# A change to a kernel

A Trainium2 kernel in Tile for eight cores. Each change is traced through the code before it is run; then its result is given, and at the end why.

## The inputs

From the reference program:

~~~python
D_MODEL = 1024
BATCH = 1
SEQ = 256
DEPTH = 1
D_MIX = 2 * D_MODEL
EPS = 1e-6
NEG_INF = -1e30
ATT_WIDTH = D_MIX // 4
ATT_HEAD_DIM = 64
ATT_HEADS = ATT_WIDTH // ATT_HEAD_DIM
MOBA_BLOCK = 256
MOBA_TOPK = 3
MOBA_Q_CHUNK = 32
SSM_WIDTH = D_MIX // 2
SSM_HEAD_DIM = 64
SSM_HEADS = SSM_WIDTH // SSM_HEAD_DIM
SSM_GROUPS = 2
SSM_STATE = 128
SSM_CONV = 4
SSM_CHUNK = 128
SSM_CONV_DIM = SSM_WIDTH + 2 * SSM_GROUPS * SSM_STATE
MLSTM_WIDTH = D_MIX // 4
MLSTM_HEAD_DIM = 128
MLSTM_HEADS = MLSTM_WIDTH // MLSTM_HEAD_DIM
MLSTM_CONV = 4
MLSTM_CHUNK = 128
FFN_HIDDEN = 11 * D_MODEL // 4
FFN_CONV = 3
PROJ_SIZES = (ATT_WIDTH, ATT_WIDTH, ATT_WIDTH,
              SSM_WIDTH, SSM_CONV_DIM, SSM_HEADS,
              2 * MLSTM_WIDTH, MLSTM_WIDTH, MLSTM_WIDTH,
              MLSTM_HEADS, MLSTM_HEADS)
P_IN = sum(PROJ_SIZES)
kernel_name = "hybrid_moba_ssd_mlstm_convglu"
~~~

The reference program's inputs, by name, type and shape, before any split over the cores:

~~~text
x: bfloat16 [1, 256, 1024]
norm1_w: bfloat16 [1, 1024]
w_in: bfloat16 [1, 1024, 6168]
q_norm_w: bfloat16 [1, 64]
k_norm_w: bfloat16 [1, 64]
ssm_conv_w: bfloat16 [1, 4, 1536]
ssm_conv_b: bfloat16 [1, 1536]
ssm_dt_bias: bfloat16 [1, 16]
ssm_a_log: bfloat16 [1, 16]
ssm_d: bfloat16 [1, 16]
ssm_norm_w: bfloat16 [1, 1024]
mlstm_conv_w: bfloat16 [1, 4, 1024]
mlstm_conv_b: bfloat16 [1, 1024]
mlstm_i_bias: bfloat16 [1, 4]
mlstm_f_bias: bfloat16 [1, 4]
mlstm_norm_w: bfloat16 [1, 512]
w_out: bfloat16 [1, 2048, 1024]
norm2_w: bfloat16 [1, 1024]
ffn_w_up: bfloat16 [1, 1024, 5632]
ffn_conv_w: bfloat16 [1, 3, 2816]
ffn_conv_b: bfloat16 [1, 2816]
ffn_w_down: bfloat16 [1, 2816, 1024]
~~~

## The kernel

This version passes the check below.

~~~python
from concourse import mybir
import concourse.bass as bass
import ml_dtypes
import numpy as np
from concourse.masks import make_identity
from concourse.replica_groups import get_cc_xor_peer_info
BF = mybir.dt.bfloat16
F32 = mybir.dt.float32
ALU = mybir.AluOpType
ACT = mybir.ActivationFunctionType
AX = mybir.AxisListType
ALL = ("core_a", "core_b", "hbm")
RG = [list(range(8))]
EPS = 1e-6
NEG = -1e30
FW = [128, 128, 96]
FO = [0, 128, 256]
def input_shard_spec():
    return {
        "ssm_d": (None, ALL),
        "norm2_w": (None, ALL),
        "ssm_dt_bias": (None, ALL),
        "ssm_a_log": (None, ALL),
        "mlstm_norm_w": (None, ALL),
        "w_out": (None, None, ALL),
        "ffn_w_down": (None, None, ALL),
        "ffn_conv_w": (None, None, ALL),
        "ffn_conv_b": (None, ALL),
    }
NR = 40
def _sel_table():
    t = np.zeros((8, NR, 15), np.float32)
    for c in range(8):
        for b, i in enumerate([c, 4 * (c % 2) + c // 2, c]):
            for j in range(5):
                t[c, 8 * j + i, 5 * b + j] = 0.5
    return t.astype(ml_dtypes.bfloat16)
def kernel(tc, ins, outs):
    nc = tc.nc
    with (
        tc.sbuf_pool(name="c", bufs=1) as cp,
        tc.sbuf_pool(name="w", bufs=1) as wp,
        tc.psum_pool(name="ps", bufs=8) as pp,
        tc.manual_schedule(),
    ):
        _body(tc, nc, ins, outs, cp, wp, pp)
def _body(tc, nc, ins, outs, cp, wp, pp):
    V, S, P, T, Y = nc.vector, nc.scalar, nc.gpsimd, nc.tensor, nc.sync
    out = outs[0]
    def ps(shape, dt=F32):
        return pp.tile(shape, dt, tag="ps", name="ps")
    def sb(name, shape, dt=F32):
        return cp.tile(shape, dt, name=name)
    def mm(o, l, r, st, sp):
        T.matmul(o, l, r, start=st, stop=sp)
    x = sb("x", [128, 2, 1024], BF)
    xv = ins["x"][0].rearrange("(a p) d -> p a d", p=128)
    w_in = ins["w_in"][0].rearrange("(k p) c -> p k c", p=128)
    S.preload_act_table_set("natural_log_exp_and_others")
    Y.dma_start(out=x[:, 0, :], in_=xv[:, 0, :])
    rown = sb("rown", [8, 128], BF)
    S.dma_start(out=rown[:], in_=ins["norm1_w"][0].rearrange("(k p) -> k p", p=128))
    S.dma_start(out=x[:, 1, :], in_=xv[:, 1, :])
    pid = Y.partition_id()
    rowsq = sb("rowsq", [NR, 128], BF)
    rowsc = sb("rowsc", [NR, 64], BF)
    rowsx = sb("rowsx", [NR, 128], BF)
    onesb = sb("onesb", [128, 128], BF)
    V.memset(onesb[:], 1.0)
    zrow = sb("zrow", [128, 256], BF)
    V.memset(zrow[:], 0.0)
    rowsb = sb("rowsb", [19, 128], BF)
    V.memset(rowsb[:], 0.0)
    wg = wp.tile([128, 8, 24], BF, name="wg")
    S.dma_start(out=wg[:, :, 0:16], in_=w_in[:, :, 4096:4112])
    S.dma_start(out=wg[:, :, 16:24], in_=w_in[:, :, 6160:6168])
    grd = sb("grd", [1, 2], BF)
    ident = sb("ident", [128, 128], BF)
    P.affine_select(out=ident[:], in_=onesb[:], compare_op=ALU.is_equal, fill=0.0, base=0,
                    pattern=[[1, 128]], channel_multiplier=-1)
    tri = sb("tri", [128, 2, 128], BF)
    V.memset(tri[:], 1.0)
    epst = sb("epst", [128, 1])
    V.memset(epst[:], EPS)
    pidV = V.partition_id()
    mhV = pidV // 2
    pidT = T.partition_id()
    grT, mqT = pidT // 4, (pidT // 2) * 2
    scw, scb = ins["ssm_conv_w"][0], ins["ssm_conv_b"][0]
    grow = sb("grow", [1, 12], BF)
    for nm, c0, w in (("ssm_dt_bias", 0, 2), ("ssm_a_log", 2, 2), ("mlstm_i_bias", 4, 4), ("mlstm_f_bias", 8, 4)):
        P.dma_start(out=grow[:, c0:c0 + w], in_=ins[nm][:, :])
    P.dma_start(out=rowsq[0:32, :], in_=ins["mlstm_conv_w"][0].rearrange("j (b p) -> (j b) p", p=128))
    P.dma_start(out=rowsq[32:40, :], in_=ins["mlstm_conv_b"][0].rearrange("(b p) -> b p", p=128))
    P.dma_start(out=rowsc[0:32, :], in_=scw[:, 1024:1536].rearrange("j (b p) -> j b p", p=64))
    P.dma_start(out=rowsc[32:40, :], in_=scb[1024:1536].rearrange("(b p) -> b p", p=64))
    P.affine_select(out=tri[:, 0, :], in_=tri[:, 0, :], compare_op=ALU.is_ge, fill=0.0, base=0,
                    pattern=[[1, 128]], channel_multiplier=-1)
    masku = sb("masku", [128, 128], BF)
    P.affine_select(out=masku[:], in_=zrow[:, 0:128], compare_op=ALU.is_ge, fill=NEG, base=0,
                    pattern=[[-1, 128]], channel_multiplier=1)
    ntri = sb("ntri", [128, 2, 128], BF)
    pre = sb("pre", [128, 3, 260], BF)
    P.memset(pre[:, :, 0:3], 0.0)
    mhalf = sb("mhalf", [128, 4])
    P.memset(mhalf[:], -0.5)
    P.dma_start(out=rowsx[0:32, :], in_=scw[:, 0:1024].rearrange("j (b p) -> j b p", p=128))
    P.dma_start(out=rowsx[32:40, :], in_=scb[0:1024].rearrange("(b p) -> b p", p=128))
    def wl(name, *parts):
        t = wp.tile([128, 8, sum(w for _, w in parts)], BF, name=name)
        o = 0
        for off, w in parts:
            Y.dma_start(out=t[:, :, o:o + w], in_=w_in[:, :, bass.ds(off, w)])
            o += w
        return t
    sel_d = nc.inline_tensor(_sel_table(), name="selt")
    selt = sb("selt", [NR, 15], BF)
    mh = pid // 2
    wqk = wl("wqk", (4112 + 512 * (pid % 2) + 128 * mh, 128))
    Y.dma_start(out=selt[:], in_=sel_d[bass.ds(pid, 1), :, :].rearrange("o r c -> (o r) c"))
    wbo = wl("wbo", (3584 + 64 * pid, 64), (5648 + 64 * pid, 64))
    wt = wl("wt", (64 * pid, 64), (64 * pid + 512, 64), (64 * pid + 1024, 64))
    wxs = wl("wxs", (2560 + 128 * pid, 128))
    wmv = wl("wmv", (5136 + 256 * mh + 64 - 64 * pid, 64), (5136 + 64 * pid, 64))
    Y.dma_start(out=rowsb[0:1, :], in_=ins["norm2_w"][:, :])
    Y.dma_start(out=rowsb[8:16, :], in_=ins["ssm_norm_w"][0].rearrange("(k p) -> k p", p=128))
    Y.dma_start(out=rowsb[16:17, 64:128], in_=ins["mlstm_norm_w"][:, :])
    Y.dma_start(out=grd[:], in_=ins["ssm_d"][:, :])
    share = sb("share", [128, 2, 256], BF)
    wout = wp.tile([128, 8, 2, 128], BF, name="wout")
    rowf = sb("rowf", [4, 352], BF)
    wup = [wp.tile([128, n, 352], BF, name=f"wup{i}") for i, n in enumerate((4, 4, 2, 4, 2))]
    wdn = [wp.tile([128, 8, 128], BF, name=f"wdn{i}") for i in range(3)]
    wz = wp.tile([128, 8, 128], BF, name="wz")
    hold = sb("hold", [64, 8], BF)
    qka = sb("qka", [128, 8, 256], BF)
    bca = sb("bca", [64, 8, 256], BF)
    ev0 = [sb(f"ev0{a}", [128, 8, 128], BF) for a in range(2)]
    ev1 = [sb(f"ev1{a}", [128, 8, 128], BF) for a in range(2)]
    sall = [sb(f"sall{a}", [8, 128], BF) for a in range(2)]
    h2a = [sb(f"h2a{a}", [128, 8, 128], BF) for a in range(2)]
    s2a = [sb(f"s2a{a}", [8, 128], BF) for a in range(2)]
    ua = [sb(f"ua{a}", [128, 3, 8, 128], BF) for a in range(2)]
    fa = [sb(f"fa{a}", [128, 8, 128], BF) for a in range(2)]
    for t in fa:
        V.memset(t[:], 0.0)
    bufs = [qka, bca] + ev0 + sall + ev1 + h2a + s2a + ua + fa
    with tc.collective(replica_groups=RG, shared_outs=[b[:] for b in bufs], sems=15) as cc:
        sems = list(cc.sems)
        held = []
        def send(dst, src, pat, hold=False):
            s = held[0][0] if held else sems.pop(0)
            inc = cc.remote_dma_broadcast_einops(dst, src, remote_sem=s, repeat=pat)
            held.append((s, inc, dst))
            if not hold:
                cc.wait_inc(s, sum(h[1] for h in held), acquire=[h[2] for h in held])
                held.clear()
        _rest(**locals())
def _rest(tc, nc, cc, sems, ins, V, S, P, T, Y, w_in, pid, share, hold, ntri, masku, out, sb, ps, mm, send, x, rown, rowsq, rowsc, rowsx, scw, scb, rowsb, onesb, zrow, wg, ident, tri, epst, pidV, mhV,
          grT, mqT, grow, grd, pre, mhalf, selt, wqk, wbo, wt, wmv, wxs, wz, wout, rowf, wup, wdn,
          qka, bca, ev0, ev1, sall, h2a, s2a, ua, fa, **_):
    FLAT = "R p f -> S p R f"
    def fill(n):
        t = ps([128, 256])
        for _ in range(n):
            mm(t[:], onesb[:], zrow[:], True, True)
    fill(6)
    n1c = sb("n1c", [128, 8])
    junk = sb("junk", [128, 1024], BF)
    ssq = sb("ssq", [128, 2])
    hT = sb("hT", [128, 8, 256], BF)
    X = [ps([128, 6, 128], BF), ps([128, 6, 128], BF), ps([128, 2, 256], BF)]
    def xt(a):
        A = slice(a * 128, a * 128 + 128)
        for k in range(8):
            T.transpose(X[a][:, k, :] if k < 6 else X[2][:, k - 6, A], x[:, a, k * 128:(k + 1) * 128], ident[:])
        S.activation(junk[:], x[:, a, :], ACT.Square, accum_out=ssq[:, a:a + 1])
    def xe(a):
        V.tensor_tensor(hT[:, 0:6, a * 128:a * 128 + 128], X[a][:],
                        n1c[:, 0:6].unsqueeze(2).to_broadcast([128, 6, 128]), ALU.mult)
    n1_ps = ps([128, 8], BF)
    T.transpose(n1_ps[:], rown[:], ident[0:8, 0:8])
    V.tensor_copy(n1c[:], n1_ps[:])
    xt(0)
    xe(0)
    xt(1)
    xe(1)
    for k in (6, 7):
        S.activation(hT[:, k, :], X[2][:, k - 6, :], ACT.Copy, scale=n1c[:, k:k + 1])
    rs = sb("rs", [128, 2])
    S.activation(rs[:], ssq[:], ACT.Ln, scale=1.0 / 1024, bias=epst[:])
    S.activation(rs[:], rs[:], ACT.Exp, scale=-0.5)
    dr = sb("dr", [128, 2, 128], BF)
    for a in range(2):
        V.tensor_scalar(dr[:, a, :], ident[:], rs[:, a:a + 1], None, ALU.mult)
    def proj(w):
        t = ps([128, 256])
        for k in range(8):
            mm(t[:], w[:, k, :], hT[:, k, :], k == 0, k == 7)
        return t
    def projt(w, n):
        t = ps([128, 2, n])
        for a in range(2):
            for k in range(8):
                mm(t[:, a, :], hT[:, k, a * 128:(a + 1) * 128], w[:, k, :], k == 0, k == 7)
        return t
    def topre(b, t):
        V.tensor_tensor(pre[:, b, 3:259], t[:], rsb[:], ALU.mult)
    dg = sb("dg", [128, 3, 4, 128], BF)
    fill(4)
    g_ps = ps([128, 2, 24])
    for a in range(2):
        for k in range(8):
            mm(g_ps[:, a, :], hT[:, k, a * 128:(a + 1) * 128], wg[:, k, :], k == 0, k == 7)
    gb_ps = ps([128, 12])
    mm(gb_ps[:], onesb[0:1, :], grow[:], True, True)
    q_ps = proj(wqk)
    pc_ps = ps([128, 5])
    mm(pc_ps[:], rowsq[:], selt[:, 5:10], True, True)
    gb = sb("gb", [128, 12])
    V.tensor_copy(gb[:], gb_ps[:])
    gt = sb("gt", [128, 2, 4])
    gbd = gb[:, 4:12].rearrange("p (t h) -> p t h", t=2)[:, :, bass.ds(mhV, 1)].rearrange("p t o -> p (t o)")
    for a in range(2):
        V.scalar_tensor_tensor(gt[:, a, 2:4],
                               g_ps[:, a, 16:24].rearrange("p (t h) -> p t h", t=2)[:, :, bass.ds(mhV, 1)]
                               .rearrange("p t o -> p (t o)"),
                               rs[:, a:a + 1], gbd, ALU.mult, ALU.add)
        V.scalar_tensor_tensor(gt[:, a, 0:2], g_ps[:, a, bass.ds(2 * pidV, 2)],
                               rs[:, a:a + 1], gb[:, 0:2], ALU.mult, ALU.add)
    na = sb("na", [128, 2, 4])
    V.scalar_tensor_tensor(na[:], gt[:], -1.0, gt[:], ALU.mult, ALU.max)
    pc = sb("pc", [128, 5])
    V.tensor_copy(pc[:], pc_ps[:])
    rb_ps = ps([128, 256])
    for a in range(2):
        mm(rb_ps[:, a * 128:(a + 1) * 128], onesb[:], dr[:, a, :], True, True)
    rsb = sb("rsb", [128, 256])
    S.copy(rsb[:], rb_ps[:])
    pc_ps2 = ps([64, 5])
    mm(pc_ps2[:], rowsc[:], selt[:, 0:5], True, True)
    pcc = sb("pcc", [64, 5])
    topre(2, q_ps)
    V.tensor_copy(pcc[:], pc_ps2[:])
    S.activation(na[:], na[:], ACT.Exp, scale=-1.0)
    S.activation(na[:], na[:], ACT.Ln, bias=1.0)
    ea = sb("ea", [128, 2])
    S.activation(ea[:], gb[:, 2:4], ACT.Exp)
    S.preload_act_table_set("exp_and_others")
    P.tensor_tensor(dg[:, 2], ident[:].unsqueeze(1).to_broadcast([128, 4, 128]),
                    pc[:, 0:4].unsqueeze(2).to_broadcast([128, 4, 128]), ALU.mult)
    P.tensor_tensor(dg[0:64, 1, :, 0:64], ident[0:64, 0:64].unsqueeze(1).to_broadcast([64, 4, 64]),
                    pcc[:, 0:4].unsqueeze(2).to_broadcast([64, 4, 64]), ALU.mult)
    for nm, r in (("q_norm_w", 0), ("k_norm_w", 1)):
        P.dma_start(out=rowsb[17 + r:18 + r, 0:64], in_=ins[nm][:, :])
    b_ps = proj(wbo)
    topre(1, b_ps)
    sp = sb("sp", [128, 2, 2])
    V.scalar_tensor_tensor(sp[:], gt[:, :, 0:2], 0.0, na[:, :, 0:2], ALU.max, ALU.add)
    R = sb("R", [128, 2, 4])
    V.tensor_copy(R[:, :, 2], gt[:, :, 2])
    V.scalar_tensor_tensor(R[:, :, 3], gt[:, :, 3], 0.0, na[:, :, 3], ALU.min, ALU.subtract)
    V.scalar_tensor_tensor(R[:, :, 0:2], sp[:], -1.0, ea[:].unsqueeze(1).to_broadcast([128, 2, 2]), ALU.mult, ALU.mult)
    Rb = sb("Rb", [128, 2, 2, 4], BF)
    V.tensor_copy(Rb[:, 0], R[:])
    V.tensor_tensor(Rb[:, 1], R[:], Rb[:, 0], ALU.subtract)
    V.tensor_scalar(ntri[:], tri[:], -1.0, None, ALU.mult)
    so = sb("so", [128, 256])
    V.memset(so[0:64, :], 1.0)
    def gate(dst, src, th):
        S.activation(th, src, ACT.Tanh)
        V.scalar_tensor_tensor(dst, th, 1.0, src, ALU.add, ALU.mult)
    cq_ps = ps([128, 256])
    mm(cq_ps[:], rowsq[:], selt[:, 9:10].to_broadcast([NR, 256]), True, False)
    for tap in range(4):
        mm(cq_ps[:], dg[:, 2, tap, :], pre[:, 2, tap:tap + 256], False, tap == 3)
    thq = sb("thq", [128, 256])
    gate(share[:, 0, :], cq_ps[:], thq[:])
    send(qka[:], share[:, 0, :], FLAT, hold=True)
    def Rrep(hl, a, j):
        return Rb[:, hl, a, j:j + 1].to_broadcast([128, 128])
    px_ps = ps([128, 4])
    mm(px_ps[:, 0:4], rowsx[:], selt[:, 10:14], True, True)
    px = sb("px", [128, 4])
    V.tensor_copy(px[:], px_ps[:])
    P.tensor_tensor(dg[:, 0], ident[:].unsqueeze(1).to_broadcast([128, 4, 128]),
                    px[:, 0:4].unsqueeze(2).to_broadcast([128, 4, 128]), ALU.mult)
    cb_ps = ps([64, 256])
    mm(cb_ps[:], rowsc[:], selt[:, 4:5].to_broadcast([NR, 256]), True, False)
    for tap in range(4):
        mm(cb_ps[:], dg[0:64, 1, tap, 0:64], pre[0:64, 1, tap:tap + 256], False, tap == 3)
    thb = sb("thb", [64, 256])
    gate(share[0:64, 1, :], cb_ps[:], thb[:])
    send(bca[:], share[0:64, 1, :], FLAT)
    Y.dma_start(out=hold[:], in_=share[0:64, 1, 0:8])
    Y.dma_start(out=wz[:], in_=w_in[:, :, bass.ds(1536 + 128 * pid, 128)])
    wov = ins["w_out"][0]
    Y.dma_start(out=wout[:, :, 0, :], in_=wov[512:1536, :].rearrange("(r p) c -> p r c", p=128))
    Y.dma_start(out=wout[0:64, :, 1, :], in_=wov[0:512, :].rearrange("(r p) c -> p r c", p=64))
    Y.dma_start(out=wout[64:128, :, 1, :], in_=wov[1536:2048, :].rearrange("(r p) c -> p r c", p=64))
    Y.dma_start(out=rowf[0:3, :], in_=ins["ffn_conv_w"][0])
    Y.dma_start(out=rowf[3:4, :], in_=ins["ffn_conv_b"][:, :])
    upv = ins["ffn_w_up"][0].rearrange("(k p) c -> p k c", p=128)
    t_ps = projt(wt, 192)
    ts = sb("ts", [128, 2, 192], BF)
    for a in range(2):
        S.activation(ts[:, a, :], t_ps[:, a, :], ACT.Copy, scale=rs[:, a:a + 1])
    m1024 = sb("m1024", [8, 128], BF)
    V.memset(m1024[:], 1.0 / 1024)
    sel = sb("sel", [8, 2, 128], BF)
    V.memset(sel[:], 1.0 / 512)
    P.affine_select(out=sel[:, 0, :], in_=sel[:, 0, :], compare_op=ALU.is_ge, fill=0.0, base=3,
                    pattern=[[0, 128]], channel_multiplier=-1)
    P.affine_select(out=sel[:, 1, :], in_=sel[:, 1, :], compare_op=ALU.is_ge, fill=0.0, base=-4,
                    pattern=[[0, 128]], channel_multiplier=1)
    gpre = sb("gpre", [128, 3, 258], BF)
    P.memset(gpre[:, :, 0:2], 0.0)
    identf = sb("identf", [128, 128])
    V.tensor_copy(identf[:], ident[:])
    xown = sb("xown", [128, 2, 128], BF)
    V.tensor_copy(xown[:], x[:, :, bass.ds(128 * pidV, 128)])
    ct_ps = ps([128, 2, 4])
    for hl in range(2):
        mm(ct_ps[:, 0, :], tri[:, 0, :], Rb[:, hl, 0, :], hl == 0, hl == 1)
    for hl in range(2):
        mm(ct_ps[:, 1, :], onesb[:], Rb[:, hl, 0, :], hl == 0, False)
        mm(ct_ps[:, 1, :], tri[:, 0, :], Rb[:, hl, 1, :], False, hl == 1)
    nL = sb("nL", [128, 2, 2])
    V.tensor_scalar(nL[:], ct_ps[:, :, 0:2], -1.0, None, ALU.mult)
    gtok = sb("gtok", [128, 2])
    V.scalar_tensor_tensor(gtok[:], R[:, :, 2], -2.42601513195981, ct_ps[:, :, 3], ALU.add, ALU.subtract)
    Pt = sb("Pt", [128, 2])
    V.tensor_scalar(Pt[:], ct_ps[:, :, 3], -0.5 * float(np.log(EPS)), None, ALU.add)
    tri2 = tri[:].rearrange("p a b -> p (a b)")
    ntri2 = ntri[:].rearrange("p a b -> p (a b)")
    gr_ps = ps([128, 256])
    for hl in range(2):
        mm(gr_ps[:], Rrep(hl, 0, 3), ntri2, hl == 0, False)
    for hl in range(2):
        mm(gr_ps[:, 128:256], Rrep(hl, 1, 3), ntri[:, 0, :], False, False)
    for a in range(2):
        for hl in range(2):
            mm(gr_ps[:, a * 128:(a + 1) * 128], Rrep(hl, a, 2), ident[:], False, a == 1 and hl == 1)
    dec = sb("dec", [128, 2, 384], BF)
    def lrows(h):
        lb = ps([128, 256])
        for hl in range(2):
            mm(lb[:], Rrep(hl, 0, h), tri2, hl == 0, False)
        for hl in range(2):
            mm(lb[:, 128:256], Rrep(hl, 1, h), tri[:, 0, :], False, hl == 1)
        return lb
    def decay(h, lb):
        S.activation(dec[:, h, 0:256], lb[:], ACT.Exp, bias=nL[:, 0, h:h + 1])
        S.activation(dec[:, h, 256:384], lb[:, 128:256], ACT.Exp, bias=nL[:, 1, h:h + 1])
    lb0 = lrows(0)
    lb1 = lrows(1)
    tq = ts[:, :, 0:128].rearrange("p a (q e) -> p a q e", q=2)
    sqr = sb("sqr", [128, 2, 2, 64], BF)
    V.tensor_tensor(sqr[:], tq, tq, ALU.mult)
    rr = sb("rr", [128, 4])
    V.tensor_reduce(rr[:].rearrange("p (a q) -> p a q", a=2), sqr[:], AX.X, ALU.add)
    V.tensor_scalar(rr[:], rr[:], 1.0 / 64, EPS, ALU.mult, ALU.add)
    P.tensor_tensor(rr[:], rr[:], mhalf[:], ALU.pow)
    M = sb("M", [128, 256])
    V.tensor_tensor_scan(M[:], gr_ps[:], zrow[:], 0.0, ALU.max, ALU.max)
    decay(0, lb0)
    wi = sb("wi", [128, 384], BF)
    S.activation(wi[:, 0:256], M[:], ACT.Exp, scale=-1.0, bias=gtok[:, 0:1])
    S.activation(wi[:, 256:384], M[:, 128:256], ACT.Exp, scale=-1.0, bias=gtok[:, 1:2])
    decay(1, lb1)
    def causal(t):
        for j in (0, 2):
            v = t[:, :, j * 128:(j + 1) * 128] if len(t.shape) == 3 else t[:, j * 128:(j + 1) * 128]
            P.affine_select(out=v, in_=v, compare_op=ALU.is_ge, fill=0.0, base=0,
                            pattern=([[0, 2]] if len(t.shape) == 3 else []) + [[1, 128]], channel_multiplier=-1)
    causal(wi)
    causal(dec)
    x_ps = proj(wxs)
    topre(0, x_ps)
    pb_ps = ps([128, 19], BF)
    T.transpose(pb_ps[:], rowsb[:], ident[0:19, 0:19])
    pcb = sb("pcb", [128, 19])
    V.tensor_copy(pcb[:], pb_ps[:])
    qsc = sb("qsc", [64, 1])
    V.scalar_tensor_tensor(qsc[:], pcb[0:64, 17:18], 0.125, pcb[0:64, 18:19], ALU.mult, ALU.mult)
    hw = sb("hw", [128, 1])
    V.tensor_scalar(hw[:], pcb[:, 16:17], 0.5, None, ALU.mult)
    H = [slice(0, 128), slice(128, 256)]
    S.activation(so[64:128, :], pre[64:128, 1, 3:259], ACT.Tanh, scale=0.5)
    P.tensor_scalar(so[64:128, :], so[64:128, :], 1.0, hw[64:128, :], ALU.add, ALU.mult)
    gd_ps = ps([128, 2])
    mm(gd_ps[:], onesb[0:1, :], grd[:], True, True)
    gd = sb("gd", [128, 2])
    V.tensor_copy(gd[:], gd_ps[:])
    mv_ps = projt(wmv, 128)
    qkn = sb("qkn", [128, 2, 2, 64], BF)
    V.tensor_tensor(qkn[:], tq, rr[:].rearrange("p (a q) -> p a q", a=2).unsqueeze(3).to_broadcast([128, 2, 2, 64]),
                    ALU.mult)
    mj = sb("mj", [128, 2, 128])
    V.tensor_tensor(mj[:], M[:].rearrange("p (a t) -> p a t", a=2), identf[:].unsqueeze(1).to_broadcast([128, 2, 128]),
                    ALU.mult)
    fl = sb("fl", [128, 2])
    V.tensor_reduce(fl[:], mj[:], AX.X, ALU.add)
    V.tensor_tensor(fl[:], fl[:], Pt[:], ALU.add)
    def two(name, shapes, dt=F32):
        return [sb(f"{name}{a}", shapes[a] if isinstance(shapes[0], list) else shapes, dt) for a in range(2)]
    xs, thx = two("xs", [128, 128], BF), two("thx", [128, 128])
    def xconv(a):
        t = ps([128, 128])
        for tap in range(4):
            mm(t[:], pre[:, 0, a * 128 + tap:a * 128 + tap + 128], dg[:, 0, tap, :], tap == 0, False)
        mm(t[:], selt[:, 14:15].to_broadcast([NR, 128]), rowsx[:], False, True)
        if a == 0:
            S.activation(thx[a][:], t[:], ACT.Tanh)
        xsp.append(t)
    xsp = []
    def xsg(a):
        V.scalar_tensor_tensor(xs[a][:], thx[a][:], 1.0, xsp[a][:], ALU.add, ALU.mult)
    xconv(0)
    xsg(0)
    dgD = sb("dgD", [128, 2, 128], BF)
    P.tensor_tensor(dgD[:], ident[:].unsqueeze(1).to_broadcast([128, 2, 128]),
                    gd[:].unsqueeze(2).to_broadcast([128, 2, 128]), ALU.mult)
    tp = [ps([64, 256], BF) for _ in range(2)]
    for q in range(2):
        for a in range(2):
            T.transpose(tp[q][:, a * 128:(a + 1) * 128], qkn[:, a, q, :], ident[:])
    aq = sb("aq", [64, 256], BF)
    ak = sb("ak", [64, 256], BF)
    V.tensor_scalar(aq[:], tp[0][:], qsc[:], None, ALU.mult)
    S.copy(ak[:], tp[1][:])
    P.tensor_tensor(wout[:, :, 0, :], wout[:, :, 0, :],
                    pcb[:, 8:16].unsqueeze(2).to_broadcast([128, 8, 128]), ALU.mult)
    mv = sb("mv", [128, 2, 129], BF)
    V.memset(mv[:, :, 128:129], 1.0)
    for a in range(2):
        S.activation(mv[:, a, 0:128], mv_ps[:, a, :], ACT.Copy, scale=rs[:, a:a + 1])
    def slot(buf, idx, lo, hi):
        return buf[:, bass.ds(idx, 1), lo:hi].rearrange("p o t -> p (o t)")
    qk_ps = ps([128, 384])
    mm(qk_ps[:, 0:256], slot(qka, mqT + 1, 0, 128), slot(qka, mqT, 0, 256), True, True)
    mm(qk_ps[:, 256:384], slot(qka, mqT + 1, 128, 256), slot(qka, mqT, 128, 256), True, True)
    St = sb("St", [128, 384], BF)
    V.tensor_tensor(St[:], qk_ps[:], wi[:], ALU.mult)
    cbp = ps([128, 384])
    for lo, o in ((0, cbp[:, 0:256]), (128, cbp[:, 256:384])):
        for j in range(2):
            mm(o, slot(bca, grT * 2 + j, lo, lo + 128), slot(bca, grT * 2 + (4 + j), lo, 256), j == 0, j == 1)
    Mt = two("Mt", [[128, 2, 128], [128, 2, 256]], BF)
    xdt = two("xdt", [128, 2, 64], BF)
    def xd(a):
        V.tensor_tensor(xdt[a][:], xs[a][:].rearrange("p (h e) -> p h e", h=2),
                        sp[:, a, :].unsqueeze(2).to_broadcast([128, 2, 64]), ALU.mult)
    def mtm(h):
        V.tensor_tensor(Mt[1][:, h, :], cbp[:, 128:384], dec[:, h, 128:384], ALU.mult)
    zr, tz = two("zr", [128, 128]), two("tz", [128, 128])
    def zproj(a, lo=0, hi=8, t=None):
        t = t or ps([128, 128])
        for k in range(lo, hi):
            mm(t[:], wz[:, k, :], hT[:, k, H[a]], k == 0, k == 7)
        return t
    def zgate(a, t):
        V.scalar_tensor_tensor(zr[a][:], t[:], 0.5, rsb[:, H[a]], ALU.mult, ALU.mult)
        S.activation(tz[a][:], zr[a][:], ACT.Tanh)
    SW = [128, 256]
    pr, mx, sm = two("pr", [[128, 128], [128, 256]], BF), two("mx", [128, 1]), two("sm", [128, 1])
    def score(a):
        t = ps([128, SW[a]])
        mm(t[:], aq[:, H[a]], ak[:, 0:SW[a]], True, False)
        mm(t[:, H[a]], ident[:], masku[:], False, True)
        return t
    def smx(a, t):
        V.tensor_reduce(mx[a][:], t[:], AX.X, ALU.max, negate=True)
    def smax(a, t):
        S.activation(pr[a][:], t[:], ACT.Exp, bias=mx[a][:], accum_out=sm[a][:])
    def srec(a):
        V.reciprocal(sm[a][:], sm[a][:])
    hm, hq, rd, hj = two("hm", [128, 129]), two("hq", [128, 1]), two("rd", [128, 1]), two("hj", [128, 128], BF)
    def num(a):
        t = ps([128, 129])
        for b in range(a + 1):
            mm(t[:], St[:, (a + b) * 128:(a + b) * 128 + 128], mv[:, b, :], b == 0, b == a)
        S.copy(hm[a][:], t[:])
    def nsq(a):
        S.activation(hj[a][:], hm[a][:, 0:128], ACT.Square, scale=128 ** -0.5, accum_out=hq[a][:])
    def norm0(a):
        den = hm[a][:, 128:129]
        V.scalar_tensor_tensor(rd[a][:], den, EPS, den, ALU.mult, ALU.mult)
    def norm(a):
        V.scalar_tensor_tensor(rd[a][:], rd[a][:], fl[:, a:a + 1], hq[a][:], ALU.max, ALU.add)
        P.tensor_tensor(rd[a][:], rd[a][:], mhalf[:, 0:1], ALU.pow)
    def hom(a):
        V.tensor_scalar(ho[a][:, 64:128], hm[a][:, 64:128], rd[a][:], None, ALU.mult)
    yz, mix0, ysq = two("yz", [128, 128]), two("mix0", [128, 128], BF), two("ysq", [128, 128], BF)
    srow = two("srow", [1, 128], BF)
    mix1, ho = two("mix1", [128, 128], BF), two("ho", [128, 128], BF)
    pt = two("pt", [[128, 128], [128, 256]], BF)
    def ymm(a):
        t = ps([128, 128])
        for h in range(2):
            o = t[64 * h:64 * h + 64, :]
            for b in range(a + 1):
                mm(o, xdt[b][:, h, :], Mt[a][:, h, H[b]], b == 0, False)
            mm(o, xs[a][:, 64 * h:64 * h + 64], dgD[:, h, :], False, True)
        return t
    def mixs(a, t, part):
        if part == 0:
            V.tensor_tensor(yz[a][:], t[:], zr[a][:], ALU.mult)
            return
        V.scalar_tensor_tensor(mix0[a][:], tz[a][:], 1.0, yz[a][:], ALU.add, ALU.mult)
    def srmm(a):
        t = ps([1, 128])
        mm(t[:], onesb[:, 0:1], ysq[a][:], True, True)
        S.copy(srow[a][:], t[:])
        send(sall[a][:], srow[a][:], "R p f -> S (R p) f")
    def ptr(a):
        t = ps([128, SW[a]], BF)
        for j in range(a + 1):
            T.transpose(t[:, H[j]], pr[a][:, H[j]], ident[:])
        ptp.append(t)
    ptp = []
    def pv(a):
        t = ps([128, 64])
        for b in range(a + 1):
            mm(t[:], pt[a][:, H[b]], ts[:, b, 128:192], b == 0, b == a)
        pvp.append(t)
    pvp = []
    def pvs(a):
        S.activation(ho[a][:, 0:64], pvp[a][:], ACT.Copy, scale=sm[a][:])
    def mixa(a):
        t = ps([128, 128], BF)
        T.transpose(t[:], ho[a][:], ident[:])
        V.tensor_tensor(mix1[a][:], t[:], so[:, H[a]], ALU.mult)
        send(ev1[a][:], mix1[a][:], FLAT)
    rgc, xg, xgb = two("rgc", [128, 2]), two("xg", [128, 128]), two("xgb", [128, 128], BF)
    gp = []
    def gproj(a):
        gp.append(ps([128, 2, 128]))
        for r in range(8):
            mm(gp[a][:, r // 4, :], ev0[a][:, r, :], wout[:, r, 0, :], r % 4 == 0, r % 4 == 3)
    def rgpow(a):
        t = ps([128, 2])
        mm(t[:], sall[a][:], sel[:, :, 0], True, True)
        V.tensor_scalar(rgc[a][:], t[:], EPS, None, ALU.add)
        P.tensor_tensor(rgc[a][:], rgc[a][:], mhalf[:, 0:2], ALU.pow)
    def rgmix1(a):
        V.scalar_tensor_tensor(xg[a][:], gp[a][:, 0], rgc[a][:, 0:1], xown[:, a, :], ALU.mult, ALU.add)
    def rgmix2(a):
        V.scalar_tensor_tensor(xgb[a][:], gp[a][:, 1], rgc[a][:, 1:2], xg[a][:], ALU.mult, ALU.add)
    V.tensor_tensor(Mt[0][:], cbp[:, 0:128].unsqueeze(1).to_broadcast([128, 2, 128]), dec[:, :, 0:128], ALU.mult)
    xd(0)
    S.activation(fl[:], fl[:], ACT.Exp, scale=-2.0)
    V.tensor_scalar(fl[:], fl[:], 1e-36, None, ALU.max)
    WUP = [(0, 0, 4), (0, 4, 4), (1, 0, 2), (1, 2, 4), (1, 6, 2)]
    def wupdma(i):
        j, k, n = WUP[i]
        Y.dma_start(out=wup[i][:], in_=upv[:, k:k + n, bass.ds(2816 * j + 352 * pid, 352)])
    def wups(j, k):
        i = next(i for i, (jj, lo, n) in enumerate(WUP) if jj == j and lo <= k < lo + n)
        return wup[i][:, k - WUP[i][1]]
    def gateload(t):
        V.memset(t[0:1, 0, 0:1], 0.0)
    dnv = ins["ffn_w_down"][0].rearrange("(r f) c -> r f c", r=8)
    def ldn(i):
        Y.dma_start(out=wdn[i][0:FW[i]], in_=dnv[:, FO[i]:FO[i] + FW[i], :].rearrange("r p c -> p r c"))
    ap_ = []
    x2 = two("x2", [128, 128])
    h2, x2q = two("h2", [128, 128], BF), two("x2q", [128, 128], BF)
    s2row = two("s2row", [1, 128], BF)
    dgf = sb("dgf", [128, 2, 3, 128], BF)
    def aproj(a):
        ap_.append(ps([128, 128]))
        for r in range(8):
            mm(ap_[a][:], wout[:, r, 1, :], ev1[a][:, r, :], r == 0, False)
    def aproj2(a):
        mm(ap_[a][:], xgb[a][:], ident[:], False, True)
    def resid(a):
        V.tensor_scalar(h2[a][:], ap_[a][:], pcb[:, 0:1], None, ALU.mult)
        send(h2a[a][:], h2[a][:], FLAT, hold=a == 1)
        S.activation(x2q[a][:], ap_[a][:], ACT.Square)
    def ssq2(a):
        t = ps([1, 128])
        mm(t[:], onesb[:, 0:1], x2q[a][:], True, True)
        S.copy(s2row[a][:], t[:])
        send(s2a[a][:], s2row[a][:], "R p f -> S (R p) f")
    def mkdgf(i):
        P.tensor_tensor(dgf[:, i], ident[:].unsqueeze(1).to_broadcast([128, 3, 128]),
                        pf[:, 4 * i + 4:4 * i + 7].unsqueeze(2).to_broadcast([128, 3, 128]), ALU.mult)
    x2t = sb("x2t", [128, 2, 128])
    def x2tr(a):
        t = ps([128, 128])
        T.transpose(t[:], x2[a][:], identf[:])
        S.copy(x2t[:, a, :], t[:])
    s0 = score(0)
    smx(0, s0)
    z0 = zproj(0)
    num(0)
    smax(0, s0)
    zgate(0, z0)
    norm0(0)
    nsq(0)
    y0 = ymm(0)
    mixs(0, y0, 0)
    mixs(0, y0, 1)
    norm(0)
    send(ev0[0][:], mix0[0][:], FLAT, hold=True)
    xconv(1)
    ptr(0)
    s1 = score(1)
    S.copy(pt[0][:], ptp[0][:])
    S.activation(ysq[0][:], mix0[0][:], ACT.Square)
    srec(0)
    z1 = zproj(1, 0, 4)
    srmm(0)
    pv(0)
    pvs(0)
    fill(4)
    smx(1, s1)
    hom(0)
    mtm(0)
    mixa(0)
    gateload(wup[2])
    gateload(wup[3])
    zproj(1, 4, 8, z1)
    S.activation(thx[1][:], xsp[1][:], ACT.Tanh)
    xsg(1)
    for i in range(4):
        wupdma(i)
    smax(1, s1)
    num(1)
    rgpow(0)
    xd(1)
    gproj(0)
    ptr(1)
    mtm(1)
    norm0(1)
    nsq(1)
    S.copy(pt[1][:], ptp[1][:])
    zgate(1, z1)
    y1 = ymm(1)
    fill(1)
    rgmix1(0)
    rgmix2(0)
    norm(1)
    srec(1)
    mixs(1, y1, 0)
    aproj(0)
    aproj2(0)
    pv(1)
    pf_ps = ps([128, 12], BF)
    for i, fw in enumerate(FW):
        T.transpose(pf_ps[0:fw, 4 * i:4 * i + 4], rowf[:, FO[i]:FO[i] + fw], ident[0:4, 0:4])
    pf = sb("pf", [128, 12])
    fill(5)
    resid(0)
    mixs(1, y1, 1)
    V.memset(pf[:], 0.0)
    for i, fw in enumerate(FW):
        V.tensor_copy(pf[0:fw, 4 * i:4 * i + 4], pf_ps[0:fw, 4 * i:4 * i + 4])
    pvs(1)
    S.activation(ysq[1][:], mix0[1][:], ACT.Square)
    S.copy(x2[0][:], ap_[0][:])
    ssq2(0)
    send(ev0[1][:], mix0[1][:], FLAT, hold=True)
    hom(1)
    srmm(1)
    x2tr(0)
    mixa(1)
    gateload(wup[4])
    wupdma(4)
    ldn(0)
    ldn(2)
    S.preload_act_table_set("gelu_and_others")
    u = [sb(f"u{a}", [128, 3, 128], BF) for a in range(2)]
    r2 = sb("r2", [128, 2])
    dgr = sb("dgr", [128, 2, 128], BF)
    def up(j, i, a, lo=0, hi=8, t=None):
        t = t or ps([128, 128])
        for k in range(lo, hi):
            mm(t[0:FW[i], :], wups(j, k)[:, FO[i]:FO[i] + FW[i]], h2a[a][:, k, :], k == 0, k == 7)
        return t
    def rms2(a):
        t = ps([128, 1])
        mm(t[:], s2a[a][:], m1024[:, 0:1], True, True)
        V.tensor_scalar(r2[:, a:a + 1], t[:], EPS, None, ALU.add)
        P.tensor_tensor(r2[:, a:a + 1], r2[:, a:a + 1], mhalf[:, 0:1], ALU.pow)
    def rmsrow(a):
        V.tensor_scalar(dgr[:, a, :], ident[:], r2[:, a:a + 1], None, ALU.mult)
        t = ps([128, 128])
        mm(t[:], onesb[:], dgr[:, a, :], True, True)
        r = sb(f"r2b{a}", [128, 128])
        S.copy(r[:], t[:])
        return r
    def gin(i, a, t, r):
        V.tensor_tensor(gpre[0:FW[i], i, 2 + a * 128:130 + a * 128], t[0:FW[i], :], r[0:FW[i], :], ALU.mult)
    def tap(i, a, j):
        return gpre[0:FW[i], i, a * 128 + j:a * 128 + j + 128]
    def gelu(i, a, t, **kw):
        ge = sb(f"ge{a}{i}", [128, 128], BF)
        S.activation(ge[0:FW[i], :], t[0:FW[i], :], ACT.Gelu, **kw)
        return ge
    def pfc(i, j):
        return pf[0:FW[i], 4 * i + j:4 * i + j + 1]
    def gconv(i, a):
        fw = FW[i]
        t = ps([128, 128])
        for j in range(3):
            mm(t[0:fw, :], dgf[0:fw, i - 1, j, 0:fw], tap(i, a, j), j == 0, j == 2)
        return t
    gc = [sb(f"gc{a}", [128, 128]) for a in range(2)]
    def conv(a, j):
        if j == 0:
            V.tensor_scalar(gc[a][:], tap(0, a, 0), pfc(0, 0), pfc(0, 3), ALU.mult, ALU.add)
        else:
            V.scalar_tensor_tensor(gc[a][:], tap(0, a, j), pfc(0, j), gc[a][:], ALU.mult, ALU.add)
    def uout(i, a, v, e):
        fw = FW[i]
        V.tensor_tensor(u[a][0:fw, i, :], v[0:fw, :], e[0:fw, :], ALU.mult)
        send(ua[a][0:fw, i], u[a][0:fw, i, :], FLAT, hold=a == 0 and i == 1)
    def vals(a, r, g):
        for i in range(3):
            gin(i, a, g[i], r)
            conv(a, i)
    def gl(i, a, c):
        return gelu(i, a, c, bias=pfc(i, 3)) if i else gelu(0, a, c)
    g = [up(0, 0, 0)]
    rms2(0)
    g.append(up(0, 1, 0, 0, 6))
    rgpow(1)
    up(0, 1, 0, 6, 8, g[1])
    mkdgf(0)
    gproj(1)
    ra = rmsrow(0)
    aproj(1)
    g.append(up(0, 2, 0))
    rgmix1(1)
    rgmix2(1)
    gin(1, 0, g[1], ra)
    aproj2(1)
    resid(1)
    mkdgf(1)
    gin(0, 0, g[0], ra)
    conv(0, 0)
    gin(2, 0, g[2], ra)
    conv(0, 1)
    conv(0, 2)
    v1 = up(1, 1, 0)
    v0 = up(1, 0, 0, 0, 6)
    ssq2(1)
    up(1, 0, 0, 6, 8, v0)
    S.copy(x2[1][:], ap_[1][:])
    V.tensor_copy(wdn[1][0:1, 0, 0:1], s2row[1][:, 0:1])
    ldn(1)
    c1 = gconv(1, 0)
    v2 = up(1, 2, 0)
    c2 = gconv(2, 0)
    e1 = gl(1, 0, c1)
    e0 = gl(0, 0, gc[0])
    e2 = gl(2, 0, c2)
    uout(1, 0, v1, e1)
    uout(0, 0, v0, e0)
    x2tr(1)
    rms2(1)
    uout(2, 0, v2, e2)
    g = [up(0, 0, 1), up(0, 1, 1)]
    g.append(up(0, 2, 1, 0, 3))
    ra = rmsrow(1)
    up(0, 2, 1, 3, 8, g[2])
    v1 = up(1, 1, 1)
    gin(1, 1, g[1], ra)
    gin(2, 1, g[2], ra)
    gin(0, 1, g[0], ra)
    conv(1, 0)
    conv(1, 1)
    c1 = gconv(1, 1)
    c2 = gconv(2, 1)
    v2 = up(1, 2, 1)
    v0 = up(1, 0, 1)
    e1 = gl(1, 1, c1)
    e2 = gl(2, 1, c2)
    uout(1, 1, v1, e1)
    conv(1, 2)
    e0 = gl(0, 1, gc[1])
    uout(2, 1, v2, e2)
    uout(0, 1, v0, e0)
    fin = two("fin", [128, 128], BF)
    ov = out[0].rearrange("(a p) d -> p a d", p=128)
    for a in range(2):
        d = ps([128, 128])
        order = ((0, 1, 2), (1, 2, 0))[a]
        for i in order:
            for r in range(8):
                mm(d[:], ua[a][0:FW[i], i, r, :], wdn[i][0:FW[i], r, :], i == order[0] and r == 0,
                   i == order[2] and r == 7)
        V.scalar_tensor_tensor(fin[a][:], d[:], r2[:, a:a + 1], x2t[:, a, :], ALU.mult, ALU.add)
    s0, s1 = sems
    for arm in tc.SwitchCoreId([mybir.EngineType.Pool], n=128):
        rank = arm.logical % 8
        peer = get_cc_xor_peer_info(arm.logical, rank)
        for a, s in ((0, s0), (1, s1)):
            cc.remote_dma(fa[a][:, rank, :], fin[a][:], remote_sem=s, pid=peer.peer_pid,
                          routing_id=peer.peer_routing_id, dma_engine_mask=peer.peer_dma_mask)
        if rank == 0:
            count = sum(bin(get_cc_xor_peer_info(arm.logical + r, r).peer_dma_mask).count("1") for r in range(8))
            for a, s in ((0, s0), (1, s1)):
                cc.wait_inc(s, count, acquire=[fa[a][:]])
    for a in range(2):
        Y.dma_start(out=ov[:, a], in_=fa[a][:].rearrange("p r f -> p (r f)"))
~~~

## The check

Each version is built for the chip and then run in the instruction-level simulator with its race detector on. The run must end, and the outputs must be finite and agree with the reference within bounds. A version can fail by a data race, a semaphore race, a deadlock, NaN or inf, wrong values, a read of memory that it has not written, or a refusal by the build. The simulator fills memory that was never written with NaN and refuses most reads of bytes that still belong to an earlier tile. Tile gives a tile its slot at its first write; tiles of one tag take their slots in the order in which the code first writes them, while other ready work may be reordered; a deadlock over slots is found when the kernel is built.

## Change 1, to the kernel above

~~~diff
--- before.py
+++ after.py
@@ -767,18 +767,22 @@
     ra = rmsrow(1)
     up(0, 2, 1, 3, 8, g[2])
     v1 = up(1, 1, 1)
+    gin(2, 1, g[2], ra)
     gin(1, 1, g[1], ra)
-    gin(2, 1, g[2], ra)
     gin(0, 1, g[0], ra)
     conv(1, 0)
-    conv(1, 1)
+    pconv = sb("pconv", [128, 128])
+    P.tensor_scalar(pconv[0:96, :], tap(2, 1, 0), pfc(2, 0), None, ALU.mult)
+    for j in (1, 2):
+        P.scalar_tensor_tensor(pconv[0:96, :], tap(2, 1, j), pfc(2, j), pconv[0:96, :], ALU.mult, ALU.add)
     c1 = gconv(1, 1)
-    c2 = gconv(2, 1)
+    c2 = pconv
     v2 = up(1, 2, 1)
     v0 = up(1, 0, 1)
     e1 = gl(1, 1, c1)
     e2 = gl(2, 1, c2)
     uout(1, 1, v1, e1)
+    conv(1, 1)
     conv(1, 2)
     e0 = gl(0, 1, gc[1])
     uout(2, 1, v2, e2)
~~~

### Trace

1. Hunks in order.
   - `gin(2, 1, ...)` moves ahead of `gin(1, 1, ...)`. Both write `gpre[.., i, 130:258]`, for i=2 and i=1.
   - A new SBUF tile `pconv`, `[128, 128]` fp32 in pool `c` (bufs=1), gets one `P.tensor_scalar` and two `P.scalar_tensor_tensor` on rows 0:96.
   - `c2 = gconv(2, 1)` goes, and with it one PSUM tile of tag `ps` and three matmuls; `c2 = pconv` replaces it.
   - `conv(1, 1)` moves from before `c1` to after `uout(1, 1, v1, e1)`. It touches `gc[1]`, `gpre[:, 0]` and `pf`.

2. The `gin` swap. Do the two calls share bytes? One writes `gpre[0:96, 2, 130:258]`, the other `gpre[0:128, 1, 130:258]`. They read `g[2]` and `g[1]`, both fully issued before the swap point, since `up(0, 2, 1, 3, 8, g[2])` precedes it. Vector waits slightly longer for `g[2]`, and the TensorE work behind it does not need `gin(1, 1)` until `c1`. Closed by the distinct index i.

3. What the new Pool reads cover. `tap(2, 1, j)` is `gpre[0:96, 2, 128+j:256+j]`.
   - j=0: columns 128..255; j=1: 129..256; j=2: 130..257.
   - Columns 128 and 129 come from `gin(2, 0, ...)`, which writes 2..129; 130..257 come from `gin(2, 1, ...)`, now earlier in the text.
   - `pfc(2, j)` is `pf[0:96, 8+j:9+j]`, filled by the `V.tensor_copy(pf[0:fw, 4 * i:4 * i + 4], ...)` loop at i=2.

   All of it is written before first use under these names, and Tile derives Vector-to-Pool waits from tile accesses.

4. Is the arithmetic the same filter? `gconv(2, 1)` multiplied by `dgf[:, 1, j]`, which `mkdgf(1)` builds from `pf[:, 8:11]`. The new chain is tap0·w0, then `in0 * scalar + in1` with (tap1, w1) and (tap2, w2). The sum is the same three terms in fp32. Bias stays outside: `gl(2, 1, c2)` passes `bias=pfc(2,3)`, as before. `gelu` slices `t[0:96, :]`, exactly the rows written, so rows 96..127 of `pconv` are never read.

5. In-place chain on Pool. The second and third ops read and write `pconv[0:96, :]` with identical patterns. The Trainium skill warns that consecutive Pool instructions are no barrier between Q7 cores when one reads partitions another core wrote. Here core k reads and writes its own partitions 16k..16k+15, cores 0..5 for 96 rows. Tile also tracks the RAW dependency between the tile accesses. No unordered pair arises.

6. Operand legality on Pool. All operands are SBUF: `gpre` bf16, `pf` fp32, `pconv` fp32, every start partition 0. GpSimd therefore touches no PSUM; that restriction would have bitten had `c2` stayed in PSUM. A `[P,1]` pointer scalar on Pool already occurs in `P.tensor_scalar(so[64:128, :], ..., 1.0, hw[64:128, :], ...)`. Is `scalar_tensor_tensor` accepted on Pool? The unchanged code only issues it on Vector, and the Trainium skill does not say either way. This remains a residual risk of a build refusal; nothing printed forbids it.

7. PSUM slots. From the second half the order is g0, g1, g2, the `rmsrow` tile, v1, c1, v2, v0, d0, d1. With eight slots, v0 is the eighth tile, d0 can take g0's place and d1 that of g1. The readers of g0 and g1 are `gin(0, 1)` and `gin(1, 1)`, neither depending on d0 or d1. v1 is released by `uout(1, 1)`, which needs e1, which needs c1, already written. No cycle over slots.

8. The `conv(1, 1)` move. `gc[1]` is written by `conv(1, 0)`, then updated by `conv(1, 1)` and `conv(1, 2)`, all on Vector, before `e0 = gl(0, 1, gc[1])`. `uout(1, 1)` waits for e1 and v1, neither fed by `gc[1]`. Chain order is preserved, so no wait runs backwards.

9. Queue and space. Of the other engines' work, Pool's new ops wait only on `gin(2, 1)`, which depends on `ra` and `g[2]`. Those depend on `send` calls textually earlier, so later sends cannot block them. `pconv` adds 512 bytes per partition. Semaphore counts are untouched: each `send` keeps its place and `hold`.

10. Weighing: data, order, slots and values all close. The riskiest new access is the Pool read of `gpre` across 128..257, closed by `gin(2, 1, g[2], ra)` standing before it. The only open point is the Pool form of `scalar_tensor_tensor`. The forecast is a pass, with a build refusal as the main alternative.

Verdict before the run: it passes the check (chance of passing: 66 in 100).

### Result

The version was refused by the build.

~~~text
ValueError: I-980: Engine Pool is invalid for TensorScalarPtr instruction. Must be DVE. A scalar_tensor_tensor runs only on the Vector engine (DVE), and the compiler refuses the program. Use nc.vector.scalar_tensor_tensor
~~~

## Trying a fix

Step 6 left this open: `P.scalar_tensor_tensor` in the `for j in (1, 2)` loop is the message's TensorScalarPtr on engine Pool, which must be DVE. Splitting it into a Pool `tensor_scalar` product and a Pool `tensor_tensor` add keeps the filter off TensorE and Vector.

~~~diff
--- before.py
+++ after.py
@@ -774,6 +774,8 @@
     pconv = sb("pconv", [128, 128])
     P.tensor_scalar(pconv[0:96, :], tap(2, 1, 0), pfc(2, 0), None, ALU.mult)
+    ptap = sb("ptap", [128, 2, 128])
     for j in (1, 2):
-        P.scalar_tensor_tensor(pconv[0:96, :], tap(2, 1, j), pfc(2, j), pconv[0:96, :], ALU.mult, ALU.add)
+        P.tensor_scalar(ptap[0:96, j - 1, :], tap(2, 1, j), pfc(2, j), None, ALU.mult)
+        P.tensor_tensor(pconv[0:96, :], pconv[0:96, :], ptap[0:96, j - 1, :], ALU.add)
     c1 = gconv(1, 1)
     c2 = pconv
~~~

Both Pool forms, `tensor_scalar` with a per-partition operand and `tensor_tensor`, already occur in the passing kernel. The three fp32 terms are unchanged, all operands start at partition 0 in SBUF, and `ptap` adds 1024 bytes per partition. Each product has its own half of `ptap`, written before it is read. The remaining risks are a refusal of this operand mix on Pool and a fault hidden behind the build error; both look small. Chance of passing: 90 in 100.

The patched version passed the check.

The run confirms that Pool takes both `tensor_scalar` and `tensor_tensor` here, and that slots, ordering and values pass with the filter there; the patched version was not run on a chip. The patch cures the fault for the check and keeps the whole change. It gives up compactness: Pool issues five instructions for the filter where three stood, and `ptap` takes 1024 bytes per partition. No other printed `scalar_tensor_tensor` is on `P`.

## Why change 1 failed

The deciding rule is about the instruction form: a `scalar_tensor_tensor` runs only on the Vector engine, whatever memory its operands lie in. The rule comes from the build's message. Before the change every such call, the filter in `conv` among them, was issued on `V`, and the taps of `gconv(2, 1)` were matmuls, so the limit was never met.

On a chip. The build refuses this version, so no program exists and nothing reaches a chip.

The trace in hindsight. Step 6 named the right risk but did not settle it. It noted that "the unchanged code only issues it on Vector" and still left a residual risk because "nothing printed forbids it". The absence of a prohibition is no evidence of legality, and its precedent on Pool, `P.tensor_scalar` on `so`, is a different call.

The printed kernel held a hint: its `scalar_tensor_tensor` calls are all on `V`, while the compute on Pool is `tensor_tensor`, `tensor_scalar`, `affine_select` and `memset`. That pattern suggests the limit but does not prove it.

Step 10 kept this as its only open point and still forecast a pass. The patched version passed with the `gin` swap, the `conv(1, 1)` move and the filter on Pool all in place, so the weighing of that one point decided the forecast.

To carry over. When a change moves arithmetic to Pool, check that engine for each instruction form, not only its operands: a `scalar_tensor_tensor` belongs to Vector alone, while `tensor_scalar` and `tensor_tensor` are accepted on Pool with the ops and operands used here.
